# A change to a kernel

A Trainium2 kernel in raw Bass. Each change is traced through the code before it is run; then its result is given, and at the end why.

## The inputs

From the reference program:

~~~python
D_MODEL = 1024
BATCH = 1
SEQ = 2048
DEPTH = 2
DEC_BATCH = 1
DEC_SEQ = 64
PAST_LEN = 2048
CHUNK = 64
N_A_LAYERS = DEPTH // 2
N_B_LAYERS = DEPTH - N_A_LAYERS
D_RNN = D_MODEL
GATE_BLOCK = 256
N_GATE_BLOCKS = D_RNN // GATE_BLOCK
CONV_W = 4
LRU_C = 8.0
HEAD_DIM = 64
N_HEADS = D_MODEL // HEAD_DIM
N_KV = 2
GROUP = N_HEADS // N_KV
WINDOW = 128
WIN_CHUNKS = WINDOW // CHUNK
EPS = 1e-6
NEG = -1e30
kernel_name = "yoco_rglru_swa_sink_stream_step"
_drawn_inputs = setup_inputs
def setup_inputs(seed: int = 0) -> dict:
    key = jax.random.key(seed)
    ks = jax.random.split(key, 32)
    f32 = jnp.float32
    nrm = lambda k, shape, scale: jax.random.normal(k, shape, f32) * scale
    u = jax.random.uniform(ks[14], (N_A_LAYERS, D_RNN), f32, 0.9, 0.999)
    return {
        "x_prompt": nrm(ks[0], (BATCH, SEQ, D_MODEL), 1.0),
        "x_sample": nrm(ks[1], (DEC_BATCH, DEC_SEQ, D_MODEL), 1.0),
        "state_conv": nrm(ks[2], (N_A_LAYERS, DEC_BATCH, CONV_W - 1, D_RNN), 1.0),
        "state_rglru": nrm(ks[3], (N_A_LAYERS, DEC_BATCH, D_RNN), 0.5),
        "cache_k_win": nrm(ks[4], (DEC_BATCH, WINDOW, N_KV, HEAD_DIM), 1.0),
        "cache_v_win": nrm(ks[5], (DEC_BATCH, WINDOW, N_KV, HEAD_DIM), 1.0),
        "norm_a": 1.0 + nrm(ks[6], (N_A_LAYERS, D_MODEL), 0.02),
        "w_in_a": nrm(ks[7], (N_A_LAYERS, D_MODEL, 2 * D_RNN), D_MODEL ** -0.5),
        "conv_w": nrm(ks[8], (N_A_LAYERS, CONV_W, D_RNN), CONV_W ** -0.5),
        "conv_b": nrm(ks[9], (N_A_LAYERS, D_RNN), 0.02),
        "w_gate_x": nrm(ks[10], (N_A_LAYERS, N_GATE_BLOCKS, GATE_BLOCK, GATE_BLOCK), GATE_BLOCK ** -0.5),
        "b_gate_x": nrm(ks[11], (N_A_LAYERS, D_RNN), 0.02),
        "w_gate_a": nrm(ks[12], (N_A_LAYERS, N_GATE_BLOCKS, GATE_BLOCK, GATE_BLOCK), GATE_BLOCK ** -0.5),
        "b_gate_a": nrm(ks[13], (N_A_LAYERS, D_RNN), 0.02),
        "lru_lambda": jnp.log(u) - jnp.log1p(-u),
        "w_out_a": nrm(ks[15], (N_A_LAYERS, D_RNN, D_MODEL), D_RNN ** -0.5),
        "norm_kv": 1.0 + nrm(ks[16], (D_MODEL,), 0.02),
        "w_kv": nrm(ks[17], (D_MODEL, 2 * N_KV * HEAD_DIM), D_MODEL ** -0.5),
        "k_norm": 1.0 + nrm(ks[18], (HEAD_DIM,), 0.02),
        "norm_b": 1.0 + nrm(ks[19], (N_B_LAYERS, D_MODEL), 0.02),
        "w_in_b": nrm(ks[20], (N_B_LAYERS, D_MODEL, 2 * N_HEADS * HEAD_DIM), D_MODEL ** -0.5),
        "q_norm": 1.0 + nrm(ks[21], (N_B_LAYERS, HEAD_DIM), 0.02),
        "sinks": nrm(ks[22], (N_B_LAYERS, N_HEADS), 0.5),
        "w_out_b": nrm(ks[23], (N_B_LAYERS, N_HEADS * HEAD_DIM, D_MODEL), (N_HEADS * HEAD_DIM) ** -0.5),
    }
def setup_inputs(seed=0):
    import zlib
    import numpy as np
    out = dict(_drawn_inputs(seed))
    spreads = {}
    factors = {'b_gate_x': 7.186,
     'b_gate_a': 8.0,
     'norm_kv': 2.853,
     'k_norm': 2.835,
     'norm_b': 8.0,
     'q_norm': 8.0,
     'sinks': 8.0}
    for name, (base, spread) in spreads.items():
        noise = np.random.default_rng([zlib.crc32(name.encode()), seed]).standard_normal(out[name].shape)
        drawn = base * np.exp(spread * noise) if base else spread * noise
        out[name] = __import__('jax').numpy.asarray(drawn.astype(out[name].dtype))
    for name, factor in factors.items():
        out[name] = (out[name] * factor).astype(out[name].dtype)
    return out
~~~

## The kernel

This version passes the check below. Parts that the changes do not touch are left out, as marked.

~~~python
from contextlib import ExitStack
import concourse.bass as bass
from concourse import mybir
from concourse.alu_op_type import AluOpType as ALU
F32 = mybir.dt.float32
F32R = mybir.dt.float32r
ACT = mybir.ActivationFunctionType
AX = mybir.AxisListType
P = 128
D = 1024
NB = D // P
SAMPLE = 64
PROMPT = 2048
TOTAL = SAMPLE + PROMPT
WINDOW = 128
CHUNK = 64
HEAD = 64
CONV = 4
HALO = CONV - 1
EPS = 1e-6
PT = 352
PN = TOTAL // PT
RT = 264
RN = TOTAL // RT
AT = 256
AN = PROMPT // AT
NG = 4
SLOTS_A, SLOTS_B = 8, 7
UNITS_IN_A, UNITS_GATE, UNITS_KV, UNITS_OUT_A = 16, 4, 2, 8
U_A1 = 0
U_GATE = U_A1 + UNITS_IN_A
U_KV = U_GATE + UNITS_GATE
U_OUT_A = U_KV + UNITS_KV
U_B1 = U_OUT_A + UNITS_OUT_A
U_OUT_B = U_B1 + 16
UNITS = U_OUT_B + 8
LOADS = 10
STAGED = 13
class Parts:
    pass
def need(eng, sem, value):
    if isinstance(value, int) and value <= 0:
        return
    eng.wait_ge(sem, value)
# ... lines 45 to 52 left out
def known(s, low, high):
    return low <= s <= high if isinstance(s, int) else True
def cols(start, n):
    return bass.ds(start, n)
def build(nc, A):
    stack = ExitStack()
    with stack:
        def sem(name):
            return stack.enter_context(nc.semaphore(name))
        def sems(name, n):
            return [sem(f"{name}{i}") for i in range(n)]
        def tensors(where):
            def sb(name, shape, dt=F32):
                return where.enter_context(nc.sbuf_tensor(name, shape, dt))
            return sb
# ... lines 68 to 89 left out
        banks = [stack.enter_context(nc.psum_tensor(f"bank{i}", [P, 512], F32)) for i in range(4, 8)]
        s_banks = stack.enter_context(nc.psum_tensor("s_banks", [P, 4, 512], F32))
        bank = [s_banks[:, i, :] for i in range(4)] + [b[:, :] for b in banks]
        N_CONST = 2
        G_A, G_KV, G_B, B_X, B_A, LAM, CB, H0, KN, QN = range(10)
        CW = 10
# ... lines 96 to 308 left out
        m.vt_done = sem("m_vt_done")
        m.va_done = sem("m_va_done")
        m.vb_done = sem("m_vb_done")
        m.out_done = sem("m_out_done")
        m.added = sem("m_added")
        m.p_zero = sem("m_p_zero")
        m.v_zero = sem("m_v_zero")
        m.v_last_zero = sem("m_v_last_zero")
        three = ((0, 0), (0, 1), (1, 0))
        def nothing(s, j):
            pass
        def at_start(m, s):
            return m.first_weights and isinstance(s, int) and s == 0
        def raw_input(m, s, blk):
            if at_start(m, s) and blk >= 4:
                return m.x_first[:, blk - 4, :]
            return m.x[:, blk % 4, :]
        def load_input(eng, m, s, blk):
            if not at_start(m, s):
                need(eng, m.x_lo, NB * s + blk - 3)
                need(eng, m.sq_done, NB * s + blk - 3)
            eng.dma_start(raw_input(m, s, blk), m.source.rearrange("(b p) t -> p b t", p=P)[:, blk, cols(s * PT, PT)])\
               .then_inc(m.x_loaded[blk if at_start(m, s) else blk % 4], 16)
        def high_input(eng, m, s, par, blk):
            if at_start(m, s):
                eng.wait_ge(m.x_loaded[blk], 16)
            else:
                eng.wait_ge(m.x_loaded[blk % 4], 16 * (2 * s + blk // 4 + (0 if m.first_weights else 1)))
            if blk == 0:
                need(eng, m.proj_done, 2 * NB * (s - 1))
                if m.first_weights and isinstance(s, int) and s == 1:
                    eng.wait_ge(m.x_lo, NB)
            nc.scalar.activation(m.hi[par][:, blk, :], raw_input(m, s, blk), ACT.Copy,
                                 scale=vec[:, m.gain, blk:blk + 1]).then_inc(m.x_hi, 1)
        def square_input(eng, m, s, blk):
            nq, n = m.sq.shape[1], NB * s + blk
            need(eng, m.sq_added, n + 1 - nq)
            nc.scalar.activation(m.sq[:, blk % nq, :], raw_input(m, s, blk), ACT.Square).then_inc(m.sq_done, 1)
        def low_input(eng, m, s, par, blk):
            n = NB * s + blk
            eng.wait_ge(m.x_hi, n + 1)
            nc.vector.scalar_tensor_tensor(out=m.lo[par][:, blk, :], in0=raw_input(m, s, blk),
                                           scalar=vec[:, m.gain, blk:blk + 1], in1=m.hi[par][:, blk, :].bitcast(F32),
                                           op0=ALU.mult, op1=ALU.subtract).then_inc(m.x_lo, 1)
        def add_input(eng, m, s, blk):
            nq, n = m.sq.shape[1], NB * s + blk
            eng.wait_ge(m.sq_done, n + 1)
            if blk == 0:
                need(eng, m.ms_done, s)
                nc.vector.tensor_copy(m.acc[:, 0, :], m.sq[:, 0, :]).then_inc(m.sq_added, 1)
            else:
                eng.wait_ge(m.sq_added, n)
                nc.vector.tensor_tensor(m.acc[:, 0, :], m.acc[:, 0, :], m.sq[:, blk % nq, :], ALU.add)\
                  .then_inc(m.sq_added, 1)
        def run_project(eng, m, body):
            if m.first_weights and eng is not nc.scalar and eng is not nc.vector:
                body(0, 0)
            body(1, 1)
            with eng.Fori(0, (PN - 2) // 2) as i:
                body(i * 2 + 2, 0)
                body(i * 2 + 3, 1)
            body(PN, PN % 2)
        def project_sync(eng, m, starts):
            def body(s, par):
                for j in range(2 * NB):
                    gate, blk = part(m, j)
                    if isinstance(s, int) and (s, j) in starts:
                        starts[s, j]()
                    if m.first_weights and isinstance(s, int) and s == PN and j == 0:
                        eng.wait_ge(stage_stored, 32 * STAGED)
                    if isinstance(s, int) and s == PN:
                        k = j - 1 if m.heads else j
                        if next_unit(m, k) is not None:
                            load_unit(eng, next_unit(m, k), m.proj_done, 2 * NB * (PN - 1) + k + 1)
                    if isinstance(s, int) and s == 0:
                        if j % 2 == 0 and j < NB:
                            load_input(eng, m, s, j)
                        if j == 4:
                            load_unit(eng, m.unit + 1)
                        if j >= NB:
                            load_unit(eng, m.unit + 2 + j - NB)
                    elif known(s, 0, PN - 1) and j < NB:
                        load_input(eng, m, s, j)
                    if isinstance(s, int) and m.first_weights and s == 1 and j < 2 * NB - 10:
                        load_unit(eng, m.unit + 10 + j)
                    if known(s, 1, PN):
                        t = s - 1
                        if m.heads and not gate:
                            continue
                        if late(m, s, j):
                            eng.wait_ge(m.late_done, j - LATE + 1)
                        elif gate:
                            eng.wait_ge(m.silu_done, NB * t + blk + 1)
                        else:
                            eng.wait_ge(m.conv_done, NB * t + blk + 1)
                        dst = m.dst[gate].rearrange("(b p) t -> p b t", p=P)
                        if m.heads:
                            eng.dma_start(dst[:, blk, cols(t * PT, PT)], m.out[:, blk % 2, :])\
                               .then_inc(m.stored[place(m, j)], 16)
                            for q in normed_at(j):
                                eng.wait_ge(m.q_normed, NB * t + q + 1)
                                eng.dma_start(m.dst[0].rearrange("(p b) t -> p b t", p=P)[:, q, cols(t * PT, PT)], m.q[:, q, :])\
                                   .then_inc(m.stored[place(m, q)], 16)
                        elif two_pieces(m, s, gate):
                            eng.dma_start(dst[:, blk, 0:SAMPLE], m.out[:, place(m, j), 0:SAMPLE])\
                               .then_inc(m.stored[place(m, j)], 16)
                            eng.dma_start(dst[:, blk, SAMPLE:PT], m.out[:, place(m, j), SAMPLE + HALO:PT + HALO])\
                               .then_inc(m.stored[place(m, j)], 16)
                        else:
                            eng.dma_start(dst[:, blk, cols(t * PT, PT)], m.out[:, place(m, j), 0:PT])\
                               .then_inc(m.stored[place(m, j)], 16)
                        if gate and not m.heads:
                            store_halves(eng, m, s, t, blk)
                    if m.first_weights:
                        stage_store(eng, s, j)
                        stage_load(eng, s, j)
            def store_halves(eng, m, s, t, blk):
                eng.wait_ge(m.out_low, NB * t + blk + 1)
                q = blk % 2
                for half, name in ((m.out_hi, "xc_hi"), (m.out_lo, "xc_lo")):
                    dst = A[name].rearrange("(b p) t -> p b t", p=P)
                    if two_pieces(m, s, 0):
                        eng.dma_start(dst[:, blk, 0:SAMPLE], half[:, q, 0:SAMPLE].bitcast(F32)).then_inc(m.halves_stored[q], 16)
                        eng.dma_start(dst[:, blk, SAMPLE:PT], half[:, q, SAMPLE + HALO:PT + HALO].bitcast(F32))\
                           .then_inc(m.halves_stored[q], 16)
                    else:
                        eng.dma_start(dst[:, blk, cols(t * PT, PT)], half[:, q, 0:PT].bitcast(F32)).then_inc(m.halves_stored[q], 16)
            run_project(eng, m, body)
            if not m.heads:
                for q in range(2):
                    eng.wait_ge(m.halves_stored[q], halves_before(PN, q))
            for j in (0, 2, 1, 3) if not m.heads else (0, 1, NB, NB + 1):
                eng.wait_ge(m.stored[place(m, j)], stored_before(m, PN, j))
        def conv_width(s):
            return PT + HALO if isinstance(s, int) and s == 1 else PT
        LATE = NB + 2
        def late(m, s, j):
            return m.heads and isinstance(s, int) and s == PN and j >= LATE
        def project_bank(m, s, j):
            return bank[7] if late(m, s, j) else m.banks[j % 4]
        def two_pieces(m, s, gate):
            return not m.heads and not gate and isinstance(s, int) and s == 1
        def project_scalar(eng, m, after):
            def body(s, par):
                t = s - 1
                if known(s, 1, PN):
                    eng.wait_ge(m.ms_done, t + 1)
                    need(eng, m.evacuated, 2 * NB * t)
                    nc.scalar.activation(m.std[:, :], m.sum_bank[:, 0:PT], ACT.Sqrt, scale=1.0 / D,
                                         bias=eps[:, 0:1]).then_inc(m.std_done, 1)
                for j in range(2 * NB):
                    gate, at = part(m, j)
                    if known(s, 1, PN):
                        if m.heads and j < NB:
                            eng.wait_ge(m.evacuated, 2 * NB * t + j + 1)
                            need(eng, m.q2_added, NB * t + j - 1)
                            if j == 0 and isinstance(s, int) and s == 1:
                                eng.wait_ge(r.kms_done, RN)
                            nc.scalar.activation(m.q2[:, j % 2, :], m.q[:, j, :], ACT.Square)\
                              .then_inc(m.q2_done, 1)
                    blk = input_place(s, j)
                    if blk is not None:
                        if m.heads and blk == 0 and isinstance(s, int) and s == 1:
                            eng.wait_ge(r.out_done, NB * RN)
                        high_input(eng, m, s, par, blk)
                        square_input(eng, m, s, blk)
                    if known(s, 1, PN):
                        if m.heads and j == NB + 1:
                            eng.wait_ge(m.qms_done, t + 1)
                            need(eng, m.q_normed, NB * t)
                            nc.scalar.activation(m.qstd[:, :], bank[6][:, 0:PT], ACT.Sqrt,
                                                 scale=1.0 / HEAD, bias=eps[:, 0:1]).then_inc(m.qstd_done, 1)
                        if gate and not late(m, s, j):
                            eng.wait_ge(m.evacuated, 2 * NB * t + j + 1)
                            nc.scalar.activation(out_part(m, j), out_part(m, j), ACT.Silu).then_inc(m.silu_done, 1)
                    unit = project_unit(m, s, j)
                    if unit is not None:
                        high_part(eng, unit)
                    if known(s, 1, PN) and not m.heads and not gate:
                        q, width = at % 2, conv_width(s)
                        eng.wait_ge(m.conv_done, NB * t + at + 1)
                        need(eng, m.halves_stored[q], halves_before(t, at))
                        nc.scalar.activation(m.out_hi[:, q, 0:width], m.out[:, place(m, j), 0:width], ACT.Copy)\
                          .then_inc(m.out_high, 1)
                    after(s, j)
                    if late(m, s, j):
                        eng.wait_ge(m.evacuated, 2 * NB * t + j + 1)
                        need(eng, m.late_done, j - LATE)
                        nc.scalar.activation(m.late_tmp[:, :], out_part(m, j), ACT.Tanh).then_inc(m.late_tanh, 1)
            if m.first_weights:
                for blk in range(NB):
                    high_input(eng, m, 0, 0, blk)
                    if blk % 3 == 0:
                        high_part(eng, m.unit + blk // 3)
                for blk in range(NB):
                    square_input(eng, m, 0, blk)
                    if blk in (2, 5, 7):
                        high_part(eng, m.unit + (3, 4, 5)[blk // 3])
            run_project(eng, m, body)
        LW_TERMS = 8
        LW_STEPS = 5 + 2 * LW_TERMS + 4
        def decays(eng, part):
            done = (0, 5, 9, 13, 17, 21)[part]
            def step(k, op):
                op.then_inc(lw_step, 1)
                eng.wait_ge(lw_step, done + k)
            e, z, z2, acc, tmp = (lw[:, k, :] for k in (1, 2, 3, 4, 5))
            if part == 0:
                eng.wait_ge(lw_act, 2)
                step(1, nc.vector.tensor_scalar(tmp, e, 2.0, None, ALU.add))
                step(2, nc.vector.reciprocal(tmp, tmp))
                step(3, nc.vector.tensor_tensor(z, e, tmp, ALU.mult))
                step(4, nc.vector.tensor_tensor(z2, z, z, ALU.mult))
                step(5, nc.vector.memset(acc, 1.0 / (2 * LW_TERMS + 1)))
            elif part <= LW_TERMS // 2:
                for i in range(2):
                    k = LW_TERMS - 1 - 2 * (part - 1) - i
                    step(2 * i + 1, nc.vector.tensor_tensor(acc, acc, z2, ALU.mult))
                    step(2 * i + 2, nc.vector.tensor_scalar(acc, acc, 1.0 / (2 * k + 1), None, ALU.add))
            else:
                step(1, nc.vector.tensor_tensor(acc, acc, z, ALU.mult))
                step(2, nc.vector.tensor_scalar(tmp, vec[:, LAM, :], -1.0, 0.0, ALU.mult, ALU.max))
                step(3, nc.vector.scalar_tensor_tensor(out=tmp, in0=acc, scalar=2.0, in1=tmp, op0=ALU.mult,
                                                       op1=ALU.add))
                nc.vector.tensor_scalar(neg_decay[:, :], tmp, -4.0, None, ALU.mult)
                nc.vector.tensor_scalar(decay[:, :], tmp, 4.0, None, ALU.mult).then_inc(lw_step, 1)
        def out_part(m, j):
            return m.out[:, part(m, j)[1] % 2 if m.heads else place(m, j), 0:PT]
        def normed_at(j):
            return range(2 * (j - NB - 2), 2 * (j - NB - 2) + 2) if NB + 2 <= j < NB + 6 else ()
        def add_query(eng, m, t, q):
            eng.wait_ge(m.q2_done, NB * t + q + 1)
            if q == 0:
                need(eng, m.qms_done, t)
                nc.vector.tensor_copy(m.qacc[:, :], m.q2[:, 0, :]).then_inc(m.q2_added, 1)
            else:
                eng.wait_ge(m.q2_added, NB * t + q)
                nc.vector.tensor_tensor(m.qacc[:, :], m.qacc[:, :], m.q2[:, q % 2, :], ALU.add).then_inc(m.q2_added, 1)
        def invert_heads(eng, m, t):
            eng.wait_ge(m.qstd_done, t + 1)
            nc.vector.reciprocal(m.qstd[:, :], m.qstd[:, :]).then_inc(m.qrec_done, 1)
        def norm_heads(eng, m, t, j):
            for q in normed_at(j):
                eng.wait_ge(m.qrec_done, t + 1)
                nc.vector.tensor_tensor(m.q[:, q, :], m.q[:, q, :], m.qstd[:, :], ALU.mult).then_inc(m.q_normed, 1)
        def project_vector(eng, m, after):
            def continue_input(s, par, j):
                blk = input_place(s, j)
                if blk is not None:
                    low_input(eng, m, s, par, blk)
                    add_input(eng, m, s, blk)
                if m.first_weights and isinstance(s, int) and s == 1 and j + 6 < 2 * NB:
                    low_part(eng, nc.vector, m.unit + j + 6)
                after(s, j)
            def body(s, par):
                t = s - 1
                if known(s, 1, PN):
                    eng.wait_ge(m.std_done, t + 1)
                    nc.vector.reciprocal(m.std[:, :], m.std[:, :]).then_inc(m.rstd_done, 1)
                for j in range(2 * NB):
                    if known(s, 1, PN):
                        eng.wait_ge(m.rstd_done, t + 1)
                        eng.wait_ge(m.proj_done, 2 * NB * t + j + 1)
                        if late(m, s, j) and j == LATE:
                            nc.vector.tensor_scalar(m.std[:, :], m.std[:, :], 0.5, None, ALU.mult).then_inc(m.rstd_done, 1)
                            eng.wait_ge(m.rstd_done, PN + 1)
                        if part(m, j)[0]:
                            need(eng, m.stored[place(m, j)], stored_before(m, t, j))
                            dst = out_part(m, j)
                        elif m.heads:
                            dst = m.q[:, j, :]
# ... lines 580 to 653 left out
        def project_tensor(eng, m, after):
# ... lines 655 to 661 left out
            def body(s, par):
# ... lines 663 to 666 left out
                for j in range(2 * NB):
                    split(eng, m.unit + j)
                    if late(m, s, j) and j == LATE:
                        eng.wait_ge(r.kv_read, 2 * RN)
                    need(eng, m.evacuated, 2 * NB * t + j - (0 if late(m, s, j) and j > LATE else 3))
                    w = slot_of(m.unit + j)
                    for n, (kt, (pw, px)) in enumerate((kt, q) for kt in range(NB) for q in three):
# ... lines 674 to 688 left out
        VECTOR_UNITS = U_B1 + 2
        def staged(u):
            return U_GATE <= u < U_GATE + STAGED
        def nth_split(u):
            return u if u < U_GATE else u - STAGED
        def loaded_count(u):
            return sum(0 if v == U_GATE else 32 if staged(v) else 16 for v in range(u % LOADS, u + 1, LOADS))
# ... lines 696 to 704 left out
        def load_unit(eng, u, freed=None, count=0):
            if freed is not None:
                eng.wait_ge(freed, count)
            if u >= LOADS and (staged(u) or staged(u - LOADS)):
                eng.wait_ge(raw_loaded[u % LOADS], loaded_count(u - LOADS))
            elif u >= LOADS:
                split(eng, u - LOADS)
            if staged(u):
                for half, name in zip(slot_of(u), ("w_hi", "w_lo")):
                    eng.dma_start(half.bitcast(F32), A[name][u - U_GATE, :, :]).then_inc(raw_loaded[u % LOADS], 16)
                return
            eng.dma_start(slot_of(u)[2], A["weights"][u, :, :]).then_inc(raw_loaded[u % LOADS], 16)
        def staged_at(s, i):
            return 0 if isinstance(s, int) and s == 1 else s * 3 + (i - 5)
        def stages(s, j, first, at):
            if isinstance(s, int) and s == 1:
                return [0] if j == first else []
            return [j // 5] if known(s, 2, PN - 1) and j < 15 and j % 5 == at else []
# ... lines 723 to 729 left out
        def stage_split_high(eng, s, j):
            for i in stages(s, j, 13, 2):
                eng.wait_ge(stage_loaded, staged_at(s, i) * 16 + 16)
                nc.scalar.activation(slot_of(U_GATE)[0], slot_of(U_GATE)[2], ACT.Copy).then_inc(stage_high, 1)
        def stage_split_low(eng, s, j):
            for i in stages(s, j, 13, 2):
                eng.wait_ge(stage_high, staged_at(s, i) + 1)
                nc.gpsimd.tensor_tensor(slot_of(U_GATE)[1], slot_of(U_GATE)[2], slot_of(U_GATE)[0].bitcast(F32), ALU.subtract).then_inc(stage_low, 1)
# ... lines 738 to 752 left out
        SLOTS_IN_R = [8, 9, 10, 11] + [6, 7] + [13, 14] + list(range(6))
        SLOTS_IN_A = [15, 16] + SLOTS_IN_R[1:] + [12]
        SLOTS_IN_B = [12, 8, 9, 10, 11, 13, 14, 15] + list(range(8))
        def slot_of(u):
            if u < U_GATE:
                return slot(SLOTS_IN_A[u - U_A1], a1.extra)
            if u < U_B1:
                return slot(SLOTS_IN_R[u - U_GATE])
            return slot(SLOTS_IN_B[u - U_B1], b1.extra) if u < U_OUT_B else slot(u - U_OUT_B)
        def high_part(eng, u):
            high, _, raw = slot_of(u)
            eng.wait_ge(raw_loaded[u % LOADS], loaded_count(u))
            nc.scalar.activation(high, raw, ACT.Copy).then_inc(w_high, 1)
        def low_part(eng, ops, u):
            high, low, raw = slot_of(u)
            eng.wait_ge(w_high, nth_split(u) + 1)
            ops.tensor_tensor(low, raw, high.bitcast(F32), ALU.subtract)\
               .then_inc(w_split_first if u < VECTOR_UNITS else w_split, 1)
        def low_units(eng, first, end):
            for u in range(first, end):
                low_part(eng, nc.gpsimd, u)
        def part(m, j):
            return divmod(j, NB) if m.heads else (j % 2, j // 2)
        def place(m, j):
            gate, blk = part(m, j)
            return 2 * gate + blk % 2
        def stored_before(m, t, j):
            gate, blk = part(m, j)
            pair = blk // 2
            if not m.heads and not gate:
                pair = 2 * pair if isinstance(t, int) and t == 0 else pair + NB // 2
            return 16 * (NB // 2 * t + pair)
        def halves_before(t, blk):
            if isinstance(t, int) and t == 0:
                return 64 * (blk // 2)
            return 32 * (NB // 2 * t + NB // 2 + blk // 2)
        def input_place(s, j):
            blk = j if isinstance(s, int) and s == 0 else j - 3
            return blk if known(s, 0, PN - 1) and 0 <= blk < NB else None
# ... lines 792 to 799 left out
        def next_unit(m, j):
            if m.heads:
                return U_OUT_B + j - NB if NB <= j < 2 * NB else None
            return U_GATE + j - 1 if 2 <= j < 2 * NB - 1 else None
# ... lines 804 to 838 left out
        def back_pair(s, g):
            t, pair, lag = (s - 1, g - 2, 1) if g >= 2 else (s - 2, g + 2, 2)
            return (t, 2 * pair) if known(s, lag, RN - 1 + lag) else None
        EARLY = {(PN, 2): 0, (PN, 6): 1, (PN, 8): 2, (PN, 11): 3, (PN, 13): 4}
        def early_turn(turn, n):
            s, g = divmod(n, NG)
            turn(s, s % 2, g)
        def run_recurrent(eng, turn, done, last, after=None):
            def body(s, par):
                for g in range(NG):
                    if not (isinstance(s, int) and NG * s + g < done):
                        turn(s, par, g)
                    if after:
                        after(s, g)
            run_steps(eng, 2, RN - 2, last, body)
        def ahead(s, par, g):
            if g < NG - 1:
                return (s, g + 1) if known(s, 0, RN - 1) else None
            return (s + 1, 0) if known(s, 0, RN - 2) else None
        def queries_inputs(s, g):
            at = {(RN, 3): (0, 1), (RN + 1, 0): (2, 3, 4), (RN + 1, 1): (5, 6, 7)}
            return at.get((s, g), ()) if isinstance(s, int) else ()
        def lagged(s, par, g, d):
            if g >= d:
                return (s, par, g - d) if known(s, 0, RN - 1) else None
            return (s - 1, 1 - par, g - d + NG) if known(s, 1, RN) else None
        def store_memory(eng, t):
            eng.wait_ge(r.kv_read, 2 * (t + 1))
            eng.dma_start(A["v"][:, cols(t * RT, RT)], r.v[:, :]).then_inc(r.v_stored, 16)
            eng.wait_ge(r.k_done, t + 1)
            eng.dma_start(A["k"][:, cols(t * RT, RT)], r.k[:, :]).then_inc(r.k_stored, 16)
        def recurrent_sync(eng):
            def load_branch(s, g):
                n, q = NG * s + g, g % 2
                need(eng, r.ix_done, n - 1)
                eng.dma_start(r.xc[:, q, :, :], xc_src[:, 2 * g:2 * g + 2, cols(s * RT, RT)])\
                   .then_inc(r.xc_loaded[q], 16)
            def load_halves(s, g):
                n, q = NG * s + g, g % 2
                need(eng, r.gates_done, 4 * (n - 1))
                for dst, src in ((r.xc_hi, xc_hi_src), (r.xc_lo, xc_lo_src)):
                    eng.dma_start(dst[:, q, :, :], src[:, 2 * g:2 * g + 2, cols(s * RT, RT)])\
                       .then_inc(r.halves_loaded[q], 16)
            def load_gate(s, g):
                n, q = NG * s + g, g % 2
                need(eng, r.y_done, n - 1)
                eng.dma_start(r.sg[:, q, :, :], sga_src[:, 2 * g:2 * g + 2, cols(s * RT, RT)])\
                   .then_inc(r.sg_loaded[q], 16)
            def load_x(pair, q):
                t, blk = pair[0], pair[1] + q
                need(eng, r.x1_stored[q], 16 * (NB // 2 * t + blk // 2))
                need(eng, r.sq_done, NB * t + blk - 1)
                need(eng, r.x1_low, NB * t + blk - 1)
                eng.dma_start(r.x1[:, q, :], x_src[:, blk, cols(t * RT, RT)]).then_inc(r.x_loaded[q], 16)
            def store_x1(pair, q):
                t, blk = pair[0], pair[1] + q
                eng.wait_ge(r.resid_done, NB * t + blk + 1)
                eng.dma_start(x1_dst[:, blk, cols(t * RT, RT)], r.x1[:, q, :]).then_inc(r.x1_stored[q], 16)
            def load_next(pair, q):
                t, blk = pair[0], pair[1] + q
                if isinstance(t, int) and t == RN - 1:
                    load_unit(eng, U_B1 + (5 if blk < 2 else 6) + blk, r.out_done, NB * t + blk + 1)
# ... lines 901 to 956 left out
            def start_gates():
                eng.wait_ge(a1.ms_done, PN)
                load_gate(0, 0)
                load_gate(0, 1)
            def third():
                load_branch(0, 3)
                load_gate(0, 2)
                load_halves(1, 0)
            def fourth():
                load_branch(1, 0)
                load_gate(0, 3)
            project_sync(eng, a1, {(PN, 0): start, (PN, 1): start_gates, (PN, 4): lambda: load_halves(0, 2),
                                   (PN, 7): lambda: load_branch(0, 2), (PN, 8): lambda: load_halves(0, 3),
                                   (PN, 10): third, (PN, 12): fourth, (PN, 13): lambda: load_halves(1, 1),
                                   (PN, 15): lambda: load_halves(1, 2)})
            run_steps(eng, 2, RN - 2, RN + 2, body)
            for u in range(U_OUT_B - 2, U_OUT_B):
# ... lines 974 to 977 left out
            def one_minus(s, par, g):
                n, q = NG * s + g, g % 2
                eng.wait_ge(r.a2_done, n + 1)
                nc.vector.scalar_tensor_tensor(out=r.th[:, q, :, :], in0=r.tr[:, q, :, :], scalar=1.0,
                                               in1=r.th[:, q, :, :], op0=ALU.add, op1=ALU.mult).then_inc(r.m2_done, 1)
# ... lines 983 to 1009 left out
            def y_high(s, par, g):
                n, q = NG * s + g, g % 2
                eng.wait_ge(r.y_done, n + 1)
                need(eng, r.out_done, NB * (s - 1))
                nc.vector.tensor_copy(r.y_hi[par][:, 2 * g:2 * g + 2, :], r.th[:, q, :, :]).then_inc(r.y_high, 1)
# ... lines 1015 to 1103 left out
            def multiplier(s, par, g):
                n, q = NG * s + g, g % 2
                eng.wait_ge(r.m2_done, n + 1)
                nc.scalar.activation(r.th[:, q, :, :], r.th[:, q, :, :], ACT.Sqrt, scale=0.25).then_inc(r.mult_done, 1)
# ... lines 1108 to 1148 left out
            def after_project(s, j):
                stage_split_high(eng, s, j)
                if isinstance(s, int) and (s, j + 1) in EARLY:
                    early_turn(turn, EARLY[s, j + 1])
            def after_slot(s, g):
                for blk in queries_inputs(s, g):
                    high_input(eng, b1, 0, 0, blk)
                    square_input(eng, b1, 0, blk)
# ... lines 1157 to 1187 left out
        def key_sum(eng, t, last):
            eng.wait_ge(r.k2_done, t + 1)
            if not last:
                eng.wait_ge(r.resid_done, NB * (t + 1) + 2)
            nc.tensor.matmul(bank[5][:, 0:RT], head_ones[:, :], r.k2[:, :], start=True, stop=True)\
              .then_inc(r.kms_done, 1)
# ... lines 1194 to 1234 left out
                    mm = nc.tensor.matmul(bank[4 + blk % 2][:, 0:RT], w[pw][:, kt * P:(kt + 1) * P],
                                          (r.y_hi, r.y_lo)[px][tp][:, kt, :], start=(i == 0), stop=(i == 3 * NB - 1))
                mm.then_inc(r.out_done, 1)
            def token_sum(t):
                eng.wait_ge(r.sq_added, NB * (t + 1))
                eng.wait_ge(r.resid_done, NB * (t + 1))
                nc.tensor.matmul(bank[5][:, 0:RT], ones[:, :], r.acc[:, :], start=True, stop=True)\
                  .then_inc(r.ms_done, 1)
            def turn(s, par, g):
                pair, tail = back_pair(s, g), known(s, 2, RN + 1)
                if isinstance(s, int) and (s, g) == (0, 0):
                    eng.wait_ge(a1.std_done, PN)
                if isinstance(s, int) and (s, g) == (1, 2):
                    eng.wait_ge(a1.evacuated, 2 * NB * PN)
                if pair:
                    tp = 1 - par if g >= 2 else par
                    out(pair[0], tp, pair[1])
                    if g != 2:
                        kv(pair[0], pair[1] - 1)
                if tail and g == 2:
                    kv(s - 2, NB - 1)
                    token_sum(s - 2)
                if tail and g == 3 and known(s, 2, RN):
                    key_sum(eng, s - 2, False)
                if known(s, 0, RN - 1):
                    gates(s, g)
                if pair:
                    out(pair[0], tp, pair[1] + 1)
                    kv(pair[0], pair[1])
            def after_project(s, j):
                if isinstance(s, int) and (s, j) in EARLY:
                    early_turn(turn, EARLY[s, j])
            project_tensor(eng, a1, after_project)
            run_recurrent(eng, turn, len(EARLY), RN + 2)
            eng.wait_ge(r.gates_read, 4 * NG * RN)
        q_src = A["qn"].rearrange("(b p) t -> p b t", p=P)
        sgb_src = A["sgb"].rearrange("(b p) t -> p b t", p=P)
        k_src = A["k"].rearrange("(n d) t -> d n t", d=HEAD)
        k0_src = A["k0"].rearrange("(n d) t -> d n t", d=HEAD)
        y_dst = A["yT"].rearrange("(b p) t -> p b t", p=P)
        LAST = AN + 1
        def unit_of(s, i):
            return i if isinstance(s, int) and s == 0 else 2 + 8 * (s - 1) + i
        def units(s):
            return 2 if isinstance(s, int) and s == 0 else 8
        EARLY_UNITS = 2 * NB - LATE
        def early_unit(j):
            return (0, j - LATE) if j < LATE + 2 else (1, j - LATE - 2)
        def lagged_unit(s, par, i, d):
            if i >= d:
                return s, par, i - d
            if isinstance(s, int) and s == 0:
                return None
            return s - 1, 1 - par, units(s - 1) + i - d
        def out_bank(ts, blk):
            return bank[6] if isinstance(ts, int) and ts == AN and blk % 2 else bank[7]
        def out_block(s, i):
            if i < 2:
                return (s - 2, NB - 2 + i) if known(s, 3, LAST) else None
            return (s - 1, i - 2) if known(s, 2, LAST - 1) else None
        def attention_sync(eng):
            def tile(s, par, parts=range(4)):
                done = m.tile_loaded[par]
                if isinstance(s, int) and s == 0:
                    eng.dma_start(m.q[0][:, 0, :, :], q_src[:, :, 0:SAMPLE]).then_inc(done, 16)
                    for e in range(2):
                        half = m.k[0][e * HEAD:(e + 1) * HEAD, :, :]
                        eng.dma_start(half[:, :, 0:WINDOW], k0_src).then_inc(done, 16)
                        eng.dma_start(half[:, :, WINDOW:WINDOW + SAMPLE], k_src[:, :, 0:SAMPLE]).then_inc(done, 16)
                    eng.dma_start(m.vt[0][:, 0:WINDOW], A["v0"]).then_inc(done, 16)
                    eng.dma_start(m.vt[0][:, WINDOW:WINDOW + SAMPLE], A["v"][:, 0:SAMPLE]).then_inc(done, 16)
                    return
                at = (s - 1) * AT + SAMPLE
                if 0 in parts and not (isinstance(s, int) and s == 1):
                    need(eng, m.y_done, unit_of(s - 1, 0))
                first = isinstance(s, int) and s == 1
                w0, width = (WINDOW, AT) if first else (0, WINDOW + AT)
                for part in parts:
                    if part == 0:
                        for e in range(2):
                            eng.dma_start(m.k[par][e * HEAD:(e + 1) * HEAD, :, w0:w0 + width],
                                          k_src[:, :, cols(at - WINDOW + w0, width)]).then_inc(done, 16)
                    if part == 1:
                        eng.dma_start(m.vt[par][:, w0:w0 + width], A["v"][:, cols(at - WINDOW + w0, width)])\
                           .then_inc(done, 16)
                    for j in ((), (0,), (1, 2), (3,))[part]:
                        eng.dma_start(m.q[par][:, j, :, :], q_src[:, :, cols(at + j * CHUNK, CHUNK)])\
                           .then_inc(done, 16)
            def tile_gate(s, par):
                if isinstance(s, int) and s == 0:
                    eng.dma_start(m.sg_sample[:, :, :], sgb_src[:, :, 0:SAMPLE]).then_inc(m.sg_loaded[0], 16)
                else:
                    eng.dma_start(m.sg[par][:, :, :], sgb_src[:, :, cols((s - 1) * AT + SAMPLE, AT)])\
                       .then_inc(m.sg_loaded[par], 16)
            def store_states():
                for state, name in ((halo_sample, "conv_sample"), (halo, "conv_prompt")):
                    eng.dma_start(A[name].rearrange("(b p) t -> p b t", p=P), state[:, :, :]).then_inc(misc_stored, 16)
                eng.wait_ge(r.h_kept, NG * RN)
                eng.dma_start(A["h_prompt"], h_last[:, :]).then_inc(misc_stored, 16)
                eng.dma_start(A["h_sample"], h_sample[:, :]).then_inc(misc_stored, 16)
                eng.wait_ge(r.v_stored, 16 * RN)
                eng.wait_ge(r.k_stored, 16 * RN)
                for name, past in (("k", "k0"), ("v", "v0")):
                    eng.dma_start(A[f"{name}_prompt"], A[name][:, TOTAL - WINDOW:TOTAL]).then_inc(misc_stored, 16)
                    sample = A[f"{name}_sample"]
                    eng.dma_start(sample[:, 0:WINDOW - SAMPLE], A[past][:, SAMPLE:WINDOW]).then_inc(misc_stored, 16)
                    eng.dma_start(sample[:, WINDOW - SAMPLE:WINDOW], A[name][:, 0:SAMPLE]).then_inc(misc_stored, 16)
            def start():
                eng.wait_ge(b1.proj_done, 2 * NB * (PN - 1))
                eng.wait_ge(b1.x_lo, NB * PN)
                eng.wait_ge(b1.sq_done, NB * PN)
                for stored in b1.stored:
                    eng.wait_ge(stored, 16 * NB)
                tile(0, 0)
                tile(1, 1)
            def gate_sample():
                eng.wait_ge(b1.proj_done, 2 * NB * (PN - 1) + NB - 1)
                tile_gate(0, 0)
            def gate_first():
                eng.wait_ge(b1.qms_done, PN)
                tile_gate(1, 1)
            def unit(s, par, i):
                ob = out_block(s, i)
                if ob:
                    load_residual(*ob)
                if 1 <= i <= 4 and known(s, 1, AN - 1):
                    tile(s + 1, 1 - par, (i - 1,))
                if i == 5 and known(s, 1, AN - 1):
                    tile_gate(s + 1, 1 - par)
            def load_residual(ts, blk):
                nth = NB * (ts - 1) + blk
                need(eng, m.added, nth - 1)
                eng.dma_start(m.xres[:, blk % 2, 0:AT], x1_dst[:, blk, cols((ts - 1) * AT + SAMPLE, AT)])\
                   .then_inc(m.xres_loaded[blk % 2], 16)
            project_sync(eng, b1, {(1, 4): lambda: store_memory(eng, RN - 1), (1, 12): store_states, (PN, 0): start,
                                   (PN, 8): gate_sample, (PN, 11): gate_first, (PN, 14): lambda: tile(2, 0, (0,)),
                                   (PN, 15): lambda: tile(2, 0, (1,))})
            load_unit(eng, U_OUT_B + NB - 1, b1.proj_done, 2 * NB * PN)
            tile(2, 0, (2,))
            run_attention(eng, unit, EARLY_UNITS)
            load_residual(AN - 1, 6)
            load_residual(AN - 1, 7)
            for blk in range(NB):
                need(eng, m.added, NB * (AN - 1) + blk - 1)
                eng.dma_start(m.xres[:, blk % 2, 0:AT], x1_dst[:, blk, TOTAL - AT:TOTAL])\
                   .then_inc(m.xres_loaded[blk % 2], 16)
                eng.dma_start(m.xres[:, blk % 2, AT:AT + SAMPLE], x1_dst[:, blk, 0:SAMPLE])\
                   .then_inc(m.xres_loaded[blk % 2], 16)
            for q in range(2):
                eng.wait_ge(m.stored[q], 16 * (4 * (AN - 1) + 8))
            eng.wait_ge(misc_stored, 160)
        def run_attention(eng, unit, done):
            def body(s, par):
                for i in range(units(s)):
                    if not (isinstance(s, int) and unit_of(s, i) < done):
                        unit(s, par, i)
            for s in range(4):
                body(s, s % 2)
            with eng.Fori(0, (AN - 4) // 2) as i:
                body(i * 2 + 4, 0)
                body(i * 2 + 5, 1)
            body(AN, 0)
        def loaded(eng, s, par):
            eng.wait_ge(m.tile_loaded[par], s * 56 + (112 if par == 0 else 56))
        def valid(s, i):
            return WINDOW - CHUNK * (i // 2) if isinstance(s, int) and s == 1 and i < 4 else 0
        def attention_tensor(eng):
            def scores(s, par, i):
                u, (j, n) = unit_of(s, i), divmod(i, 2)
                if i == 0:
                    eng.wait_ge(m.k_scaled, s + 1)
                if isinstance(s, int) and s == 0:
                    eng.wait_ge(b1.evacuated, 2 * NB * (PN - 1) + LATE)
                need(eng, m.exp_done, 4 * (u - 1))
                v0 = valid(s, i)
                for e in range(2):
                    rows = slice(e * HEAD, (e + 1) * HEAD)
                    for bp in range(2):
                        blk = 4 * n + 2 * bp
                        mm = nc.tensor.matmul(s_banks[:, 2 * (i % 2) + e, bp * 192 + v0:(bp + 1) * 192],
                                              m.q[par][rows, j, blk:blk + 2, :].rearrange("p b t -> p (b t)"),
                                              m.k[par][rows, n, j * CHUNK + v0:j * CHUNK + 192],
                                              start=True, stop=True, skip_group_check=True)
                mm.then_inc(m.s_done, 1)
            def transpose_p(s, par, i):
                u = unit_of(s, i)
                eng.wait_ge(m.p_done, u + 1)
                need(eng, m.pta_done, u)
                need(eng, m.ptb_done, u)
                if i == 0:
                    eng.wait_ge(m.va_done, s + 1)
                    eng.wait_ge(m.vb_done, s + 1)
                for k in range(4):
                    nc.tensor.transpose(bank[4][:, k * P:(k + 1) * P], m.p[:, i % 2, k, 0:P], ident[:, :])
                for e in range(2):
                    last = m.p_last[:, i % 2, 2 * e:2 * e + 2, :].rearrange("p b k -> p (b k)")
                    mm = nc.tensor.transpose(bank[5][:, e * P:(e + 1) * P], last, ident[:, :])
                mm.then_inc(m.t_done, 1)
            def transpose_v(s, par):
                before = unit_of(s, 0)
                need(eng, m.pta_done, before)
                need(eng, m.ptb_done, before)
                loaded(eng, s, par)
                if isinstance(s, int) and s == 0:
                    eng.wait_ge(b1.std_done, PN)
                if isinstance(s, int) and s == 1:
                    eng.wait_ge(m.v_zero, 1)
                pairs = 2 if isinstance(s, int) and s == 0 else 5
                for k in range(min(pairs, 4)):
                    nc.tensor.transpose(bank[4][:, k * P:(k + 1) * P], m.vt[par][:, k * CHUNK:k * CHUNK + P], ident[:, :])
                k = pairs - 1
                nc.tensor.transpose(bank[5][:, 0:P], m.vt[par][:, k * CHUNK:k * CHUNK + P], ident[:, :])
                nc.tensor.transpose(bank[5][0:HEAD, P:2 * P], m.vt[par][:, pairs * CHUNK:(pairs + 1) * CHUNK], ident[:, :])\
                  .then_inc(m.vt_done, 1)
            def values(s, par, i):
                u, (j, n) = unit_of(s, i), divmod(i, 2)
                eng.wait_ge(m.pta_done, u + 1)
                eng.wait_ge(m.ptb_done, u + 1)
                eng.wait_ge(m.va_done, s + 1)
                eng.wait_ge(m.vb_done, s + 1)
                need(eng, m.y_done, u)
                if isinstance(s, int) and (s, i) == (0, 0):
                    eng.wait_ge(b1.qstd_done, PN)
                for e in range(2):
                    nc.tensor.matmul(bank[6][e * HEAD:(e + 1) * HEAD, 0:AT], m.v[par][:, j, n * HEAD:(n + 1) * HEAD],
                                     m.pt_a[:, e * AT:(e + 1) * AT], start=True, stop=False, skip_group_check=True)
                for bp in range(2):
                    for e in range(2):
                        mm = nc.tensor.matmul(bank[6][e * HEAD:(e + 1) * HEAD, bp * P:(bp + 1) * P],
                                              m.v_last[par][:, bp, j, n * HEAD:(n + 1) * HEAD],
                                              m.pt_b[:, e * P:(e + 1) * P], start=False, stop=True,
                                              skip_group_check=True)
                mm.then_inc(m.pv_done, 1)
            def output(ts, tp, blk, width):
                nth = NB * (ts - 1) + blk
                last = isinstance(ts, int) and ts == AN
                split(eng, U_OUT_B + blk)
                eng.wait_ge(m.y_low, 2 + 8 * ts)
                need(eng, m.added, nth - 1 if last and blk else nth)
                w = slot_of(U_OUT_B + blk)
                for n, (kt, (pw, px)) in enumerate((kt, c) for kt in range(NB) for c in three):
                    mm = nc.tensor.matmul(out_bank(ts, blk)[:, 0:width], w[pw][:, kt * P:(kt + 1) * P],
                                          (m.y_hi, m.y_lo)[px][tp][:, kt, 0:width], start=(n == 0),
                                          stop=(n == 3 * NB - 1))
                mm.then_inc(m.out_done, 1)
            def unit(s, par, i):
                one, two, ob = lagged_unit(s, par, i, 1), lagged_unit(s, par, i, 2), out_block(s, i)
                scores(s, par, i)
                if two:
                    values(*two)
                if one:
                    transpose_p(*one)
                if ob:
                    output(ob[0], par if i < 2 else 1 - par, ob[1], AT)
                if i == 0:
                    transpose_v(s, par)
            def after_queries(s, j):
                if isinstance(s, int) and (s, j) == (1, 0):
                    key_sum(eng, RN - 1, True)
                if late(b1, s, j):
                    es, ei = early_unit(j)
                    unit(es, es % 2, ei)
            project_tensor(eng, b1, after_queries)
            eng.wait_ge(b1.evacuated, 2 * NB * PN)
            run_attention(eng, unit, EARLY_UNITS)
            s, par = LAST, LAST % 2
            for i in range(2):
                values(*lagged_unit(s, par, i, 2))
                if i == 0:
                    transpose_p(*lagged_unit(s, par, i, 1))
                output(s - 2, par, NB - 2 + i, AT)
            for blk in range(NB):
                output(s - 1, 1 - par, blk, AT + SAMPLE)
        def attention_vector(eng):
# ... lines 1509 to 1546 left out
            def read_pt_b(s, i):
                u = unit_of(s, i)
                eng.wait_ge(m.t_done, u + 1)
                need(eng, m.pv_done, u)
                nc.vector.tensor_copy(m.pt_b[:, :], bank[5][:, 0:2 * P]).then_inc(m.ptb_done, 1)
# ... lines 1552 to 1599 left out
            def after_project(s, j):
# ... lines 1601 to 1604 left out
                if late(b1, s, j):
                    es, ei = early_unit(j)
                    unit(es, es % 2, ei)
                    eng.wait_ge(b1.late_tanh, j - LATE + 1)
                    gate = out_part(b1, j)
                    nc.vector.scalar_tensor_tensor(out=gate, in0=b1.late_tmp[:, :], scalar=1.0, in1=gate, op0=ALU.add,
# ... lines 1611 to 1622 left out
        def y_part(parts, s, par, i):
            j, n = divmod(i, 2)
            if isinstance(s, int) and s == 0:
                return parts[AN % 2][:, 4 * n:4 * n + 4, AT:AT + SAMPLE]
            return parts[par][:, 4 * n:4 * n + 4, j * CHUNK:(j + 1) * CHUNK]
        def residual_count(ts, blk):
            if isinstance(ts, int) and ts == AN:
                return 16 * (4 * (AN - 1) + 2 * (blk // 2 + 1))
            return 16 * (4 * (ts - 1) + blk // 2 + 1)
# ... lines 1632 to 1655 left out
            def read_pt_a(s, i):
                u = unit_of(s, i)
                eng.wait_ge(m.t_done, u + 1)
                need(eng, m.pv_done, u)
                nc.scalar.activation(m.pt_a[:, :], bank[4][:, :], ACT.Copy).then_inc(m.pta_done, 1)
# ... lines 1661 to 1683 left out
            def after_queries(s, j):
                if late(b1, s, j):
                    es, ei = early_unit(j)
                    unit(es, es % 2, ei)
# ... lines 1688 to 1697 left out
            def low(s, par, i):
                u, q = unit_of(s, i), i % 2
                eng.wait_ge(m.y_high, u + 1)
                nc.gpsimd.tensor_tensor(y_part(m.y_lo, s, par, i), m.y[:, q, :, :],
                                        y_part(m.y_hi, s, par, i).bitcast(F32), ALU.subtract).then_inc(m.y_low, 1)
# ... lines 1703 to 1760 left out
        def _(eng):
            eng.wait_ge(const_made, 5)
            eng.wait_ge(const_pool, 2)
            recurrent_tensor(eng)
            attention_tensor(eng)
INPUTS = {"xT": (D, TOTAL), "conv0": (D, HALO), "k0": (P, WINDOW), "v0": (P, WINDOW),
          "weights": (UNITS, P, D), "vec": (P, 16, NB), "sinks": (P, 8)}
OUTPUTS = {"yT": (D, TOTAL), "conv_prompt": (D, HALO), "conv_sample": (D, HALO), "h_prompt": (P, NB),
           "h_sample": (P, NB), "k_prompt": (P, WINDOW), "v_prompt": (P, WINDOW), "k_sample": (P, WINDOW),
           "v_sample": (P, WINDOW)}
SCRATCH = {"w_hi": (STAGED, P, D), "w_lo": (STAGED, P, D), "xc": (D, TOTAL), "xc_hi": (D, TOTAL), "xc_lo": (D, TOTAL), "sga": (D, TOTAL), "x1": (D, TOTAL), "qn": (D, TOTAL), "sgb": (D, TOTAL),
           "k": (P, TOTAL), "v": (P, TOTAL)}
def layout(inputs):
    import numpy as np
    g = {k: np.asarray(v) for k, v in inputs.items()}
    def columns(w):
        n = w.shape[1] // P
        return w.reshape(NB, P, n, P).transpose(2, 1, 0, 3).reshape(n, P, D)
# ... lines 1779 to 1785 left out
    def blocks(v):
        return v.reshape(NB, P).T
    def heads(v):
        return np.tile(np.tile(v, 2)[:, None], (1, NB))
# ... lines 1790 to 1803 left out
def program(nc):
    aps = {}
    for kind, group in (("ExternalInput", INPUTS), ("ExternalOutput", OUTPUTS), ("Internal", SCRATCH)):
        for name, shape in group.items():
            aps[name] = nc.dram_tensor(f"{name}_dram", shape, F32, kind=kind).ap()
    build(nc, aps)
# ... lines 1810 to 1819 left out
    def rows(a):
        return np.ascontiguousarray(a.T)[None, None]
    def state(a):
        return np.ascontiguousarray(a.T).reshape(1, 1, D)
    def window(a):
        return np.ascontiguousarray(a.T).reshape(1, WINDOW, 2, HEAD)
# ... lines 1826 to 1829 left out
~~~

## The check

Each version is built for the chip and then run in the instruction-level simulator with its race detector on. The run must end, and the outputs must be finite and agree with the reference within bounds. A version can fail by a data race, a semaphore race, a deadlock, NaN or inf, wrong values, a read of memory that it has not written, or a refusal by the build. The simulator fills memory that was never written with NaN and refuses most reads of bytes that still belong to an earlier tile.

## Change 1, to the kernel above

~~~diff
--- before.py
+++ after.py
@@ -441,7 +441,7 @@
                 eng.wait_ge(m.stored[place(m, j)], stored_before(m, PN, j))
         def conv_width(s):
             return PT + HALO if isinstance(s, int) and s == 1 else PT
-        LATE = NB + 2
+        LATE = NB
         def late(m, s, j):
             return m.heads and isinstance(s, int) and s == PN and j >= LATE
         def project_bank(m, s, j):
@@ -1367,10 +1367,11 @@
                 eng.dma_start(m.xres[:, blk % 2, 0:AT], x1_dst[:, blk, cols((ts - 1) * AT + SAMPLE, AT)])\
                    .then_inc(m.xres_loaded[blk % 2], 16)
             project_sync(eng, b1, {(1, 4): lambda: store_memory(eng, RN - 1), (1, 12): store_states, (PN, 0): start,
-                                   (PN, 8): gate_sample, (PN, 11): gate_first, (PN, 14): lambda: tile(2, 0, (0,)),
-                                   (PN, 15): lambda: tile(2, 0, (1,))})
+                                   (PN, 8): gate_sample, (PN, 10): gate_first, (PN, 12): lambda: tile(2, 0, (0,)),
+                                   (PN, 13): lambda: tile(2, 0, (1,)), (PN, 14): lambda: tile(2, 0, (2,)),
+                                   (PN, 15): lambda: tile(2, 0, (3,))})
             load_unit(eng, U_OUT_B + NB - 1, b1.proj_done, 2 * NB * PN)
-            tile(2, 0, (2,))
+            tile_gate(2, 0)
             run_attention(eng, unit, EARLY_UNITS)
             load_residual(AN - 1, 6)
             load_residual(AN - 1, 7)
~~~

### Trace

1. Hunks.
 - Hunk 1: `LATE` goes from 10 to 8. It moves `late`, `project_bank` (bank 7), the scalar Tanh path, `EARLY_UNITS`, `early_unit` and the `scores` wait.
 - Hunk 2: in the last b1 step, `gate_first` moves from 11 to 10. `tile(2, 0)` parts 0 to 3 sit at j = 12 to 15. After the loop `tile_gate(2, 0)` replaces part 2. Buffers: `m.k[0]`, `m.vt[0]`, `m.q[0]`, `m.sg[0]`, `m.sg[1]`; semaphores: `tile_loaded[0]`, `sg_loaded`.

2. Unit numbering. PN = 2112/352 = 6. `EARLY_UNITS = 2 * NB - LATE` = 8. j = 8, 9 give units (0,0), (0,1), and j = 10 to 15 give (1,0) to (1,5). `unit_of(1, 5)` = 7, so `run_attention` skips 0 to 7 and resumes at (1,6). No unit is lost or doubled.

3. Are all loads for tile 2 still issued once? The skipped sync units i = 1 to 5 of s = 1 would have issued parts 0 to 3 and the gate. They now come from j = 12, 13, 14, 15 and the line after the loop. The parts give 2 + 2 + 2 + 1 = 7 DMAs, +112 on `tile_loaded[0]`. `loaded` for s = 2 asks 112 + 112 = 224, and tile 0 gave 7 × 16 = 112. The sum matches.

4. Does part 0 overwrite tile 0 while it is read? It waits `need(eng, m.y_done, unit_of(s - 1, 0))`, which is 2, so both sample units are finished. Parts 1 to 3 follow on the same sequencer, so that wait precedes their issue.

5. Can sync hang at j = 12 on y_done 2? Values of unit (0,1) run in tensor unit (1,1), j = 11. Sync has by then stored late blocks j = 8 to 11. The vector write at j = 12 needs `stored_before`, 16 × (20 + 2), met by blocks 0 and 2 of this step (j = 8 and 10); j = 13 is met through j = 11. The old position paired part 0 with unit (1,2) at j = 14; the new one pairs it with the same unit at j = 12. No printed dependence returns to the blocked sync.

6. Project banks against scores. Scores write banks 0 to 3 and wait `b1.evacuated` ≥ 80 + 8 = 88, so j = 0 to 7 have been read. Late blocks use bank 7. At j = 8 the tensor waits `r.kv_read` 2·RN and evacuated 85; at j = 9 it waits 89, at j = 15 it waits 95. Each write to bank 7 therefore follows the previous evacuation.

7. Vector halving. `m.std` is halved at j = 8, after the query blocks j = 0 to 7 on that engine. `rstd_done` reaches 7 and `eng.wait_ge(m.rstd_done, PN + 1)` asks 7. Every gate block of the last step then uses Tanh, and sync waits `late_done` 1 to 8 instead of `silu_done`. The printed waits on `silu_done` lie only in the non-late branch, so the missing eight increments starve none of them.

8. Could bank 6 be hit early? Head sums are read there by the scalar Sqrt at j = 9. The first `values` is at (1,0), j = 10, and waits `b1.qstd_done` PN, which that Sqrt posts. Ordered.

9. Does the scalar wait for `qms_done` at j = 9 form a cycle? Scalar has finished unit (0,0) and Tanh of j = 8. Vector's printed needs of the scalar at j = 8 come from those. Tensor at j = 9 waits evacuated 89. `transpose_p(0,0)` comes in unit (0,1), inside the call to `after`. The place of the head sum relative to that call, and of `scale_keys`, is left out; the printed `after_queries` holds no head sum.

10. Does `late_tmp`, or a buffer of early units, share bytes with `q2` or `qacc`? Units 0 and 1 now run before the query statistics finish. `gate_first` still waits `b1.qms_done` before filling `m.sg[1]`. The allocations are left out, so overlap of the others cannot be decided here.

11. Weight slots: b1 units j = 0 to 7 use slots 8 to 15 of `SLOTS_IN_B`. Scores at j = 8 wait for evacuation of all eight, so their matmuls have read them. Output units still load after `proj_done` of the matching unit, with k = j − 1.

12. Does `tile_gate(2, 0)` lose a guard? It still follows `load_unit(..., b1.proj_done, 2 * NB * PN)`. The old parts 2 and 3 in between had no waits, so its protection is unchanged. Parts 2 and 3 now precede that wait, but at j = 14 `late_done` 6 has been met. They write other j slices of the same `m.q[0]` that tile 0 already wrote at `start`, whose waits cover `x_lo`, `sq_done` and 80 projections.

13. Weighing: counts, banks and waits agree in the printed lines. The riskiest new access is scores from j = 8 on into banks 0 to 3, closed by `eng.wait_ge(b1.evacuated, 2 * NB * (PN - 1) + LATE)`. The remaining risk is the unseen placement of `scale_keys` and the head sum, or an alias with `qacc`. The forecast is a pass, with moderate confidence.

Verdict before the run: it passes the check (chance of passing: 57 in 100).

### Result

The version passed the check. It also gave the right result on a Trainium2 chip.

## Why change 1 passed

A near version deadlocked:

~~~text
DeadlockException: Deadlock detected!
simulate(): machine quiescent with 19 timeline(s) still parked — deadlock:
  core 0 I-12861: parked on SemWait { wait: SyncWait { sync_type: semaphore, id: 225, ant_name: Some("m_tile_loaded0"), wait_mode: sem_ge_imm, wait_value: Some(224), wait_reg: None }, receive_overhead_ns: 7 }
  core 0 I-20796: parked on SemWait { wait: SyncWait { sync_type: semaphore, id: 231, ant_name: Some("m_k_scaled"), wait_mode: sem_ge_imm, wait_value: Some(3), wait_reg: None }, receive_overhead_ns: 12 }
[cut]
~~~

From that version to this one:

~~~diff
--- before.py
+++ after.py
@@ -1368,8 +1368,9 @@
                    .then_inc(m.xres_loaded[blk % 2], 16)
             project_sync(eng, b1, {(1, 4): lambda: store_memory(eng, RN - 1), (1, 12): store_states, (PN, 0): start,
-                                   (PN, 8): gate_sample, (PN, 11): gate_first, (PN, 14): lambda: tile(2, 0, (0,)),
-                                   (PN, 15): lambda: tile(2, 0, (1,))})
+                                   (PN, 8): gate_sample, (PN, 10): gate_first, (PN, 12): lambda: tile(2, 0, (0,)),
+                                   (PN, 13): lambda: tile(2, 0, (1,)), (PN, 14): lambda: tile(2, 0, (2,)),
+                                   (PN, 15): lambda: tile(2, 0, (3,))})
             load_unit(eng, U_OUT_B + NB - 1, b1.proj_done, 2 * NB * PN)
-            tile(2, 0, (2,))
+            tile_gate(2, 0)
             run_attention(eng, unit, EARLY_UNITS)
             load_residual(AN - 1, 6)
~~~

The change is easiest to break in the hand-off of tile 2's loads. With `LATE = NB`, `EARLY_UNITS = 2 * NB - LATE` is 8, so `run_attention` skips units 0 to 7, up to (1, 5). On the sync queue, the body of those skipped units would have issued parts 0 to 3 (i = 1 to 4) and the gate (i = 5).

In the near version, the old entries give part 0, part 1 and, after the loop, part 2. That is 2 + 2 + 2 DMAs, 96. Nothing issues part 3 or `tile_gate(2, 0)`. With tile 0's 112, `m.tile_loaded[0]` stops at 208. `loaded` for s = 2 asks `s * 56 + 112` = 224, the value parked in I-12861. The parked wait on `m_k_scaled` ≥ 3 is `scores` at s = 2 (`s + 1`), likely its consequence, since the scaling code is left out.

This version adds `(PN, 15): lambda: tile(2, 0, (3,))`, which supplies the last 16, and `tile_gate(2, 0)` for the gate. Under the former `LATE = NB + 2`, six units were early, and (1, 4) and (1, 5) still issued both. The deciding rule comes from the code: a semaphore wait must be fed by loads that are actually issued.

The trace in hindsight. Step 3 decided it: skipped units i = 1 to 5 matched against the explicit loads, 7 × 16 = 112, total 224. Step 5's recount also holds: y_done 2 comes from unit (0, 1), whose values run at j = 11, and 16 × (20 + 2) = 352 is met by the stores at j = 8 and 10. Steps 6 to 8 recount correctly: 88, 85, 89, 95, 7. 

Step 13 named scores in banks 0 to 3 as the riskiest access, whereas the near run broke at the load hand-off that step 3 had closed. The doubts in steps 9 and 10 rested on left-out lines; the result settles that no deadlock or harmful overlap arises there in these runs.

To carry over. When a constant moves how many pipeline units run early and the main loop skips them, list every load the skipped bodies would have issued on the load queue, and check that each is issued elsewhere exactly once, by summing its semaphore against the next wait.
